# A change to a kernel

A Trainium2 kernel in raw Bass. Each change is traced through the code before it is run; then its result is given, and at the end why.

## The inputs

From the reference program:

~~~python
D_MODEL = 1024
BATCH = 1
SEQ = 256
DEPTH = 1
N_MIXERS = 4
RMS_EPS = 1e-6
N_MOD = 6
SB_HEADS = 16
SB_HEAD_DIM = D_MODEL // SB_HEADS
SB_QBLOCK = 128
GLA_HEADS = 4
GLA_DK = D_MODEL // (2 * GLA_HEADS)
GLA_DV = D_MODEL // GLA_HEADS
GLA_GATE_RANK = 16
GLA_GATE_TAU = 16.0
GLA_CHUNK = 64
GLA_IN = 2 * GLA_HEADS * GLA_DK + 2 * GLA_HEADS * GLA_DV + GLA_GATE_RANK
CONV_WIDTH = 3
DIL_PATTERNS = ((128, 1), (512, 4), (2048, 16))
DIL_GROUPS = len(DIL_PATTERNS)
DIL_HEADS = 8
DIL_HEAD_DIM = 64
DIL_QBLOCK = 128
MOE_GROUPS = 4
MOE_PER_GROUP = 8
MOE_EXPERTS = MOE_GROUPS * MOE_PER_GROUP
MOE_TOPK = 2
MOE_D_FF = D_MODEL // 2
MOE_BLOCK = 128
N_SB = (DEPTH + 3) // N_MIXERS
N_GLA = (DEPTH + 2) // N_MIXERS
N_CONV = (DEPTH + 1) // N_MIXERS
N_DIL = DEPTH // N_MIXERS
CHUNK = 64
M_HEADS = 4
M_HEAD_DIM = D_MODEL // M_HEADS
M_WIDTH = M_HEADS * M_HEAD_DIM
CONV_K = 4
SGU_BLOCK = 128
SGU_GROUPS = 4
SGU_WIDTH = D_MODEL
SGU_GROUP_DIM = SGU_WIDTH // SGU_GROUPS
def setup_inputs(seed=0):
    out = dict(first_inputs(seed))
    for name, value in second_inputs(seed + 1).items():
        if name != "x":
            out[name + "_2"] = value
    return out
def setup_inputs(seed=0):
    import zlib
    import numpy as np
    out = dict(_drawn_inputs(seed))
    spreads = {}
    factors = {'ada_b': 3.695,
     'norm_g': 4.145,
     'moe_b_grp': 8.0,
     'moe_b_exp': 8.0,
     'mlstm_conv_b_2': 8.0,
     'mlstm_b_igate_2': 200.0,
     'mlstm_head_norm_g_2': 4.508,
     'sgu_norm_g_2': 4.004,
     'sgu_norm_b_2': 30.099,
     'ffn2_norm_g_2': 3.111}
    for name, (base, spread) in spreads.items():
        noise = np.random.default_rng([zlib.crc32(name.encode()), seed]).standard_normal(out[name].shape)
        drawn = base * np.exp(spread * noise) if base else spread * noise
        out[name] = __import__('jax').numpy.asarray(drawn.astype(out[name].dtype))
    for name, factor in factors.items():
        out[name] = (out[name] * factor).astype(out[name].dtype)
    return out
~~~

## The kernel

This version passes the check below. Parts that the changes do not touch are left out, as marked.

~~~python
from contextlib import ExitStack
import concourse.bass as bass
from concourse import mybir
FP32 = mybir.dt.float32
INT32 = mybir.dt.int32
F32R = mybir.dt.float32r
ALU = mybir.AluOpType
ACT = mybir.ActivationFunctionType
AX = mybir.AxisListType.X
P = 128
D = 1024
T = 256
NT = T // P
KD = D // P
NB = 512
RMS_EPS = 1e-6
LN_EPS = 1e-5
HEADS, DH = 16, 64
BLK = 3 * P
GROUPS, EXPERTS, FF_E = 4, 32, 512
CAP = 32
EG = P // CAP
NEG = EXPERTS // EG
# ... lines 24 to 27 left out
MH, MD = 4, 256
CONV_K = 4
SG, SGC = 4, 256
RING_A, RING_B, RING_E = 6, 3, 10
# ... lines 32 to 39 left out
class BankPlan:
    def __init__(self):
        self.uses, self.emptied, self.filled, self.turn = {}, [0] * 8, [0] * 8, 0
    def use(self, name, bank=None, fills=1):
        if bank is None:
            bank = self.turn % 8
            self.turn += 1
        self.uses[name] = (bank, self.emptied[bank], self.filled[bank])
        self.emptied[bank] += 1
        self.filled[bank] += fills
def plan_banks():
    plan = BankPlan()
    def transposes(j):
        for tt in range(NT):
# ... lines 54 to 65 left out
        for tt in range(NT):
# ... lines 67 to 79 left out
    plan.turn = 0
# ... lines 81 to 85 left out
    plan.turn = 0
    transposes(1)
    for half in range(2):
        plan.use(("gate2", half), bank=7 - half)
    plan.use(("router", 1), bank=4)
    def ffn(n):
        plan.turn = 0
        for j in range(FF // 256):
            if n and not j:
                for tt in range(NT):
                    plan.use(("tok", tt), bank=tt)
                plan.use(("actT",), bank=4)
            else:
                plan.use(("gate", n, j), bank=2 * (j % 2))
                plan.use(("up", n, j), bank=2 * (j % 2) + 1)
# ... lines 101 to 107 stand in the diff
    for tt in range(NT):
        plan.use(("mv", 0, tt))
    plan.use(("if",))
    for u in range(4):
# ... lines 112 to 124 left out
    for tt in range(NT):
        plan.use(("mv", 1, tt))
    for u in range(4):
        for tt in range(NT):
# ... lines 129 to 134 left out
        for tt in range(NT):
            plan.use(("mo", u, tt))
    for u in range(2):
        for tt in range(NT):
            plan.use(("mgm", u, tt))
    for tt in range(NT):
        for half in range(2):
            plan.use(("sv", tt, half))
    for u in range(2):
        for tt in range(NT):
# ... lines 145 to 147 left out
        for tt in range(NT):
# ... lines 149 to 152 left out
class Chain:
    def __init__(self, engine, sem):
        self.engine, self.sem, self.count = engine, sem, 0
    def step(self, ins):
        self.count += 1
        ins.then_inc(self.sem, 1)
        return self.count
    def link(self, ins):
        self.engine.wait_ge(self.sem, self.step(ins))
    def wait(self, count):
        self.engine.wait_ge(self.sem, count)
def build_program(nc, x_in, c_in, ada_w, ada_b, norm_g, final_g, sb_w_in, sb_w_out, moe_w_grp, moe_b_grp,
# ... lines 165 to 169 left out
    with ctx:
# ... lines 171 to 189 left out
        def sem(name):
            return ctx.enter_context(nc.semaphore(name))
        BASE = -(-nc.sbuf_base // 64) * 64
        TAIL, TAIL_END, REST, REST_END = RING_B * SLOT, RING_A * SLOT, 32792, 53192
# ... lines 194 to 197 left out
        hn = sb("hn", [P, NT, D])
        gain0 = sb("gain0", [P, D])
        gain1 = sb("gain1", [P, D])
        ident = sb("ident", [P, P])
# ... lines 202 to 210 left out
        ss = sb("ss", [P, 7, NT, 2])
        rs = sb("rs", [P, 8, NT])
# ... lines 213 to 216 left out
        wif = sb("wif", [P, KD, 2 * MH])
# ... lines 218 to 221 left out
        rows84 = sb("rows84", [84, P])
        psum = ctx.enter_context(nc.psum_tensor("psum", [P, 8, NB], FP32))
# ... lines 224 to 279 left out
        squares_of = area("squares_of", REST + 11264, NT, D)
        prod = area("prod", REST + 12288, 2, NB)
        def by_gate(b, tt=None):
# ... lines 283 to 298 left out
        wifh, wifl = wifp[:, :, 0, 0:2 * MH], wifp[:, :, 1, 0:2 * MH]
# ... lines 300 to 307 left out
        cols = small[:, 0:84]
# ... lines 309 to 321 left out
        x_in_s, c_in_s, vec_in_s, rt_s, colrow_s, ws_s, if_s, gsg_s, out_s = (sem(n) for n in (
            "x_landed", "c_landed", "vectors_landed", "router_landed", "colrows_landed", "ws_landed", "if_landed",
            "gain_sg_landed", "out_stored"))
        gain_in = [sem(f"gain_landed{i}") for i in range(8)]
# ... lines 326 to 337 left out
        tap_s, wif_s, wif_zero = sem("conv_tap"), sem("wif_split"), sem("wif_cleared")
        c_silu, c_rep = sem("c_silu"), sem("c_rep")
        x_ready, xg_s, var_s, root_s2 = sem("x_ready"), sem("x_times_gain"), sem("x_inverse_mean"), sem("x_inverse_root")
        ss_ready = sem("ss_ready")
# ... lines 342 to 363 left out
        main, over = Experts("moe", 0), Experts("over", RING_A)
# ... lines 365 to 377 left out
        def open_bank(pe, name):
            b, n, _ = uses[name]
            if n:
                pe.wait_ge(bank_free[b], n)
            return psum[:, b, :]
        def filled(ins, name):
            ins.then_inc(bank_full[uses[name][0]], 1)
        def await_full(eng, name, nth=1):
            b, _, f = uses[name]
            eng.wait_ge(bank_full[b], f + nth)
            return psum[:, b, :]
        def emptied(ins, name):
            ins.then_inc(bank_free[uses[name][0]], 1)
# ... lines 391 to 393 left out
        def order_of(j):
            if j == 4:
                return [(tt, half) for half in range(2) for tt in range(NT)]
            return [(tt, half) for tt in range(NT) for half in range(2)]
        def nth_part(j, tt, half):
            return 2 * NT * (j - 2) + order_of(j).index((tt, half)) + 1
        def part_of(t, tt, half):
            return t[:, tt, NB * half:NB * half + NB]
# ... lines 402 to 481 left out
        def raw_half(h):
            n, i, _ = halves[h]
            unit, flat = units_b[n], slot_b(n)
# ... lines 485 to 489 left out
        def split_half(h, part):
            unit, flat = units_b[halves[h][0]], part[split_buffer(h)]
# ... lines 492 to 503 left out
        def early_raw(h):
            flat = slot_a(at_a[early_unit(h)])
# ... lines 506 to 508 left out
        def early_half(h, part):
            flat = part[early_buffer(h)]
# ... lines 511 to 530 left out
        def by_k(flat, k=KD):
# ... lines 532 to 534 left out
        def _(sp):
            def load_k(slot, view, cols, landed):
                dst = by_k(slot)
# ... lines 538 to 556 left out
            for n, unit in enumerate(units_a):
# ... lines 558 to 567 left out
                else:
                    view = {"qkv": sbin_v, "out": sbout_v}[unit[0]]
                    if unit == ("qkv", 0):
                        dst = slot_a(n).rearrange("p (k f n) -> p f k n", k=KD, f=2)
# ... lines 572 to 580 left out
            def expert_rows(u, e, dst, landed):
                dst = dst.rearrange("p (e n) -> p e n", e=2)
# ... lines 583 to 589 left out
            def down_row(n, row, landed):
                g, u = n // UNITS_PER_GROUP, n % UNITS_PER_GROUP
                dst = slots_e[n % RING_E][0].rearrange("p (e k n) -> p e k n", e=2, k=2)
# ... lines 593 to 608 left out
            for n in range(expert_total - 2):
                g, u = n // UNITS_PER_GROUP, n % UNITS_PER_GROUP
                dst, from_ring = slots_e[n % RING_E]
# ... lines 612 to 636 left out
            for n, unit in enumerate(units_b):
# ... lines 638 to 641 left out
                dst, s = slot_b(n), wb_in[n % RING_B]
                if unit[0] == "in":
                    view, j = ffin_v[unit[1]], unit[2]
                    dst = dst.rearrange("p (k w n) -> p k w n", k=KD, w=2)
# ... lines 646 to 648 left out
                elif unit[0] == "down":
                    view, j = ffout_v[unit[1]], unit[2]
                    k = min(4, NF - 4 * j)
                    dst = dst.rearrange("p (k n) -> p k n", k=4)
# ... lines 653 to 666 left out
        def _(pool):
            chain = Chain(pool, pool_s)
# ... lines 669 to 673 left out
            g.memset(eps[:, 0:1], RMS_EPS).then_inc(consts, 1)
            g.memset(eps[:, 1:2], LN_EPS).then_inc(consts, 1)
            chain.wait(last)
# ... lines 677 to 698 left out
            for p in range(PAIRS + 1):
                for i in range(2):
                    h = 2 * p + i
                    if p < PAIRS:
                        pool.wait_ge(z_sp, h + 1)
                        keep_causal(diag(att_sp[:, h % 4, :]), z_spm)
# ... lines 705 to 711 stand in the diff
                m = diag(decay[:, h, :])
                g.affine_select(out=m, in_=m, compare_op=ALU.is_ge, fill=0.0, base=0,
                                pattern=[[0, 2], [1, P]], channel_multiplier=-1).then_inc(dm_s, 1)
            pool.wait_ge(gain_in[5], 16)
# ... lines 716 to 727 left out
        def _(act):
            a = nc.scalar
            chain = Chain(act, act_s)
# ... lines 731 to 738 left out
            def square(i, tt, half):
                await_copied(act, {4: ("down", 0, 2 * tt + half), 5: ("mout", half, tt), 6: ("down", 1, 2 * tt + half)}[i])
                squared[half] = chain.step(a.activation(part_of(hn, tt, half), part_of(x, tt, half), ACT.Square,
                                                        scale=D ** -0.5, accum_out=ss[:, i, tt, half:half + 1]))
                if half == 0:
                    chain.wait(squared[0])
                    squared[0] = chain.step(a.activation(ss[:, i, tt, 0:1], ss[:, i, tt, 0:1], ACT.Identity,
                                                         bias=eps[:, 0:1]))
            def root(i, tt):
                chain.wait(squared[1])
# ... lines 749 to 763 stand in the diff
                    a.activation(ss[:, 2, tt, 1:2], rs[:, 2, tt:tt + 1], ACT.Sqrt).then_inc(root_s2, 1)
            def root_of_variance(n, var):
                a.preload_act_table_set("sqrt_and_others")
                act.wait_ge(var_ready, n + 1)
                a.activation(var, var, ACT.Sqrt, bias=eps[:, 1:2]).then_inc(inv_ready, 1)
            def ada_part(n):
# ... lines 770 to 775 left out
                act.sem_inc(part_s, 1)
# ... lines 777 to 783 left out
            b = await_full(act, ("squares", 0))
            emptied(a.activation(rs_row, b[:, 0:T], ACT.Sqrt, scale=1.0 / D, bias=eps[:, 0:1]), ("squares", 0))
            await_copied(act, ("squares", 0))
            act.sem_inc(root_s, 1)
            def early_high(h, f=None):
# ... lines 789 to 801 left out
                if h:
                    a.activation(early_half(h, ewh), early_raw(h), ACT.Copy).then_inc(early_h, 1)
# ... lines 804 to 814 left out
            for u in range(4):
                early_high(2 * u + 2)
                b = await_full(act, ("qk", u, 0))
                emptied(a.activation(qkT[:, 4 * u:4 * u + 2, :], by_k(b, 2), ACT.Copy,
                                     scale=DH ** -0.5 if u < 2 else 1.0), ("qk", u, 0))
# ... lines 820 to 877 left out
            def expert_copies(it, S):
                act.wait_ge(S.x_full, 2 * it + 2)
                for c in range(4, KD):
                    last = a.activation(m_xT[:, c, :], psum[:, 1, P * (c - 4):P * (c - 4) + P], ACT.Identity,
                                        scale=expert_cols[:, 0, c:c + 1], bias=expert_cols[:, 1, c:c + 1])
# ... lines 883 to 906 left out
            def split_to(limit):
                while given[0] < min(limit, len(halves)):
                    h = given[0]
                    n = halves[h][0]
                    if h == 1:
                        act.wait_ge(main.used, NEG * UNITS_PER_GROUP)
# ... lines 913 to 915 left out
                    src, dst = raw_half(h), split_half(h, wh)
                    if units_b[n] == ("down", units_b[n][1], n_out - 1):
                        assert NF - 4 * (n_out - 1) == 2
                    a.activation(dst, src, ACT.Copy).then_inc(split_h, 1)
                    given[0] += 1
            def split_first(w):
                if w == 0:
                    act.wait_ge(main.used, last_in_ring(RING_B) + 1)
                    act.wait_ge(first_gate_in, 16)
                else:
                    act.wait_ge(wb_in[0], 16)
                a.activation(split_half(0, wh)[:, :, w, :], raw_half(0)[:, :, w, :], ACT.Copy).then_inc(split_h, 1)
                given[0] = 1
            def step(n, *work):
                split_to(first_half[min(n + 1, len(units_b))] + 1)
                for w in work:
                    w()
                split_to(first_half[min(n + 1, len(units_b))] + 2 if n + 1 < len(units_b) else len(halves))
            def high_of_hT(j, tt, half):
                b = await_full(act, ("T", j, tt, half))
                a.activation(hTh[:, 4 * half:4 * half + 4, P * tt:P * tt + P], by_k(b, 4), ACT.Copy).then_inc(hTh_s, 1)
            def ffn(n):
                def silu(j):
                    if n and not j:
                        for tt in range(NT):
                            b = await_full(act, ("tok", tt))
                            a.activation(by_gate(sil, tt), by_gate(b)[:, :, 0, :], ACT.Silu).then_inc(tok_s, 1)
                        return
                    b = await_full(act, ("gate", n, j))
                    if j >= 2:
                        act.wait_ge(prod_s, n * n_in + j - 1)
                    emptied(a.activation(sil[:, j % 2, :], b, ACT.Silu), ("gate", n, j))
                def high(j):
                    if n and not j:
                        b = await_full(act, ("actT",))
                        a.activation(actTh[:, 0:2, :], by_k(b, 2), ACT.Copy).then_inc(act_h, 1)
                        return
                    act.wait_ge(prod_s, n * n_in + j + 1)
# ... lines 954 to 966 stand in the diff
                split_to(first_half[base + n_in + n_out - 1] + (1 if n else 3))
            split_first(0)
            two_norms()
# ... lines 970 to 980 stand in the diff
            a.preload_act_table_set("sqrt_and_others")
            for half in range(2):
                square(4, 0, half)
# ... lines 984 to 992 left out
            act.dma_start(gain0, row(ffn2_norm_g[0])).then_inc(gain_in[6], 16)
# ... lines 994 to 1006 left out
            def tap(n):
# ... lines 1008 to 1010 left out
                for f in range(2):
                    ft = 2 * n + f
                    last = a.activation(conv[:, n % 2, T * f:T * f + T], b[:, T * f:T * f + T], ACT.Identity,
                                        scale=cols[:, 48 + ft:49 + ft], bias=cols[:, 64 + ft:65 + ft])
# ... lines 1015 to 1027 left out
            def decays():
                for i in range(2):
                    await_copied(act, ("Mbc", i))
                    for h in (2 * i, 2 * i + 1):
                        a.activation(decay[:, h, :], decay[:, h, :], ACT.Exp, scale=-1.0).then_inc(d_s, 1)
                await_copied(act, ("Mt",))
                a.activation(small[:, 160:168], small[:, 160:168], ACT.Exp, scale=-1.0).then_inc(em_s, 1)
# ... lines 1035 to 1093 left out
        def _(dve):
            v = nc.vector
            chain = Chain(dve, dve_s)
# ... lines 1097 to 1129 left out
            def ada_col(n):
                a = ADA_ORDER[n]
                b = await_full(dve, ("col", a))
                ins = v.tensor_tensor(acol[:, a, :], b[:, 0:KD], bias_col(a), ALU.add)
                emptied(ins, ("col", a))
                await_copied(dve, ("col", a))
                if a in (SC1, SC2):
                    dst, g = (g1n, vcol[:, 48:56]) if a == SC1 else (g2n, vcol[:, 56:64])
# ... lines 1138 to 1152 left out
            def early_part(h, i):
                dve.wait_ge(early_h, h + 1)
                ks = slice(4 * i, 4 * i + 4)
                ins = v.tensor_tensor(early_half(h, ewl)[:, ks], early_raw(h)[:, ks],
# ... lines 1157 to 1241 left out
            for u in range(2):
                for i in range(2):
                    b = await_full(dve, ("out", u, i))
                    for f in range(2):
# ... lines 1246 to 1248 left out
                        ins = v.scalar_tensor_tensor(xT[:, c, :], b[:, T * (f if c < 7 else 0):][:, 0:T], acol[:, G1, c:c + 1],
# ... lines 1250 to 1266 left out
            def rt(at, *shape):
# ... lines 1268 to 1270 left out
                flat = route[:, at:at + size]
# ... lines 1272 to 1291 left out
            for tt in range(NT):
                ins = v.scalar_tensor_tensor(logit[:, tt, :], b[:, 40 * tt:40 * tt + 36], rs2[:, tt:tt + 1], rbias,
# ... lines 1294 to 1304 left out
            v.tensor_tensor(gl_e, gl, wide(gmax, GROUPS), ALU.subtract).then_inc(r_diff, 1)
# ... lines 1306 to 1311 left out
            v.tensor_tensor(e2, top2, top1, ALU.subtract).then_inc(r_diff, 1)
            first_max(oh2, pm, top2, EXPERTS, t32)
            v.tensor_tensor(chosen, oh1, oh2, ALU.add).then_inc(r_sel, 1)
# ... lines 1315 to 1326 left out
            ins = v.scalar_tensor_tensor(posm, b[:, 0:64].rearrange("p (a n) -> p a n", a=NT), 1.0, chosen,
# ... lines 1328 to 1330 left out
            def expert_steps(g, it, S, steps):
                def per_slot(t):
                    return t[:, :, bass.ds(g * EG, EG)].unsqueeze(3).to_broadcast([P, NT, EG, CAP])
                final = S is main and it == NEG - 1
# ... lines 1335 to 1337 left out
                v.tensor_tensor(m_sel, slots, per_slot(posm if S is main else posm_over), ALU.is_equal).then_inc(S.steps, 1)
                dve.wait_ge(S.steps, steps)
                v.tensor_tensor(m_wsel, m_sel, per_slot(gw), ALU.mult).then_inc(S.sel, 1)
                dve.wait_ge(S.x_full, 2 * it + 1)
# ... lines 1342 to 1344 left out
                last.then_inc(S.xv, 1)
                dve.wait_ge(S.x_full, 2 * it + 2)
                v.tensor_copy(m_wT, psum[:, 3, 0:T].rearrange("p (a n) -> p a n", a=NT)).then_inc(S.xv, 1)
                dve.wait_ge(S.sg, it + 1)
                await_units(dve, S, it, KD)
                v.tensor_tensor(m_h.rearrange("p (c q) -> p q c", c=KF_E), m_sg.rearrange("p (q c) -> p q c", c=KF_E),
                                psum[:, 5, :].rearrange("p (q c) -> p q c", c=KF_E), ALU.mult).then_inc(S.h, 1)
                await_units(dve, S, it, UNITS_PER_GROUP)
                await_copied(dve, ("gate2", 1))
# ... lines 1354 to 1366 stand in the diff
            for g in range(NEG - 1):
                if g == 1:
                    link(v.tensor_copy(posm_over, posm))
                    dve.wait_ge(r_done, 1)
                    longest = dve.value_load(maxcount, min_val=0, max_val=T)
                expert_steps(g, g, main, g + 1)
            with dve.If(longest > CAP):
                dve.sem_inc(over.acc, 1)
                with dve.Fori(0, ROUNDS - 1) as r:
                    with dve.If(longest > (r + 1) * CAP):
                        v.tensor_scalar(posm_over, posm_over, float(-CAP), None, ALU.add).then_inc(over.steps, 1)
                        with dve.Fori(0, NEG) as g:
                            expert_steps(g, r * NEG + g, over, r * (NEG + 1) + g + 2)
                    dve.end_ifs()
# ... lines 1381 to 1387 stand in the diff
                while given[0] < min(limit, len(halves)):
                    h = given[0]
                    dve.wait_ge(split_h, h + 2)
                    v.tensor_tensor(split_half(h, wl), raw_half(h), split_half(h, wh).bitcast(FP32), ALU.subtract)\
                     .then_inc(split_l, 1)
                    given[0] += 1
            def split_first(w):
                dve.wait_ge(split_h, w + 1)
                v.tensor_tensor(split_half(0, wl)[:, :, w, :], raw_half(0)[:, :, w, :],
                                split_half(0, wh).bitcast(FP32)[:, :, w, :], ALU.subtract).then_inc(split_l, 1)
                given[0] = 1
            def step(n, *work):
                split_to(first_half[min(n + 1, len(units_b))] + 1)
                for w in work:
                    w()
                split_to(first_half[min(n + 1, len(units_b))] + 2 if n + 1 < len(units_b) else len(halves))
            def rest_of_hT(j, tt, half):
                name = ("T", j, tt, half)
                b = bank(name)
                dve.wait_ge(hTh_s, nth_part(j, tt, half))
                sl = (slice(None), slice(4 * half, 4 * half + 4), slice(P * tt, P * tt + P))
                emptied(v.tensor_tensor(hTl[sl], by_k(b, 4), hTh[sl].bitcast(FP32), ALU.subtract), name)
            def ffn(n):
                def product(j):
                    if n and not j:
                        for tt in range(NT):
                            b = await_full(dve, ("tok", tt))
                            dve.wait_ge(tok_s, tt + 1)
                            emptied(v.tensor_tensor(by_gate(prod, tt), by_gate(sil, tt), by_gate(b)[:, :, 1, :],
                                                    ALU.mult), ("tok", tt))
                        for tt in range(NT):
                            await_copied(dve, ("tok", tt))
                        dve.sem_inc(prod_s, 1)
                        return
                    await_copied(dve, ("gate", n, j))
                    b = await_full(dve, ("up", n, j))
                    if j >= 2:
                        dve.wait_ge(rest_s, n * n_in + j - 1)
                    emptied(v.tensor_tensor(prod[:, j % 2, :], sil[:, j % 2, :], b, ALU.mult), ("up", n, j))
                    await_copied(dve, ("up", n, j))
                    dve.sem_inc(prod_s, 1)
                def rest(j):
                    dve.wait_ge(act_h, n * n_in + j + 1)
                    if n and not j:
                        emptied(v.tensor_tensor(actTl[:, 0:2, :], by_k(bank(("actT",)), 2),
                                                actTh[:, 0:2, :].bitcast(FP32), ALU.subtract), ("actT",))
                        await_copied(dve, ("actT",))
                        dve.sem_inc(rest_s, 1)
# ... lines 1436 to 1445 stand in the diff
                split_to(first_half[base + n_in + n_out - 1] + (1 if n else 3))
            def down(n, tt, half):
                name = ("down", n, 2 * tt + half)
# ... lines 1449 to 1481 stand in the diff
            down(0, 1, 0)
            rest_of_hT(3, 0, 0)
            rest_of_hT(3, 0, 1)
            down(0, 1, 1)
            norm(4, gain0, 1)
            for half in range(2):
                rest_of_hT(3, 1, half)
# ... lines 1489 to 1497 left out
            def gates_in():
                dve.wait_ge(if_s, 48)
# ... lines 1500 to 1502 left out
                ins = v.tensor_tensor(gates, b[:, 0:16].rearrange("p (a n) -> p a n", a=NT),
# ... lines 1504 to 1509 left out
                v.scalar_tensor_tensor(lf, gates[:, :, MH:], 0.0, fabs3, ALU.min, ALU.subtract).then_inc(lf_s, 1)
            def conv_pair(u):
                for k in range(1, CONV_K):
                    for i in range(2):
# ... lines 1514 to 1518 left out
                        for f in range(2):
# ... lines 1520 to 1522 left out
                            ins = v.scalar_tensor_tensor(o, b[:, T * f:T * f + T - k], w, o, ALU.mult, ALU.add)
# ... lines 1524 to 1528 left out
                    if k < CONV_K - 1:
                        chain.wait(taps[1])
            taps = [0, 0]
            def running():
# ... lines 1533 to 1535 left out
                v.tensor_tensor(u8, gates[:, :, 0:MH], b8, ALU.subtract).then_inc(u_s, 1)
# ... lines 1537 to 1617 left out
            def spatial_out():
                for tt in range(NT):
                    for half in range(2):
                        b = await_full(dve, ("sv", tt, half))
                        for i in range(2):
                            s = 2 * half + i
                            part = zu[:, tt, SGC * s:SGC * s + SGC]
                            ins = v.scalar_tensor_tensor(part, b[:, SGC * i:SGC * i + SGC], cols[:, 80 + s:81 + s],
                                                         part, ALU.add, ALU.mult)
                        emptied(ins, ("sv", tt, half))
            def merge(u):
                sl = slice(NB * u, NB * u + NB)
                for tt in range(NT):
# ... lines 1631 to 1633 left out
                    ins = v.tensor_tensor(hn[:, tt, sl], hn[:, tt, sl], zu[:, tt, sl], ALU.add)
# ... lines 1635 to 1690 left out
        def _(pe):
            t = nc.tensor
            def keep_busy(b, n):
                for _ in range(n):
                    t.matmul(b[:, 0:P], ident, ident, start=True, stop=True, skip_group_check=True)
# ... lines 1696 to 1726 left out
            def product(dst, stationary, moving, first, final):
                (sh, sl), (mh, ml) = stationary, moving
                t.matmul(dst, sh, mh, start=first, stop=False, skip_group_check=True)
                t.matmul(dst, sh, ml, start=False, stop=False, skip_group_check=True)
                return t.matmul(dst, sl, mh, start=False, stop=final, skip_group_check=True)
# ... lines 1732 to 1777 left out
            def ada_col(n):
# ... lines 1779 to 1781 left out
                cols = b[:, 0:KD].rearrange("p (h q) -> p q h", h=2)
# ... lines 1783 to 1820 left out
            for p in range(PAIRS + 2):
# ... lines 1822 to 1825 left out
                if p < PAIRS:
# ... lines 1827 to 1833 left out
                    for i, (q, k, b) in enumerate(heads):
                        last = t.matmul(b[:, T:BLK], k[:, P:T], q[:, P:T], start=False, stop=True,
                                        skip_group_check=True)
                        filled(last, ("z", 2 * p + i))
                if 1 <= p <= PAIRS:
                    for g in (2 * p - 2, 2 * p - 1):
# ... lines 1840 to 1842 left out
                        last = t.matmul(b[:, P:T], neg_ones, s[:, T:BLK], start=False, stop=True,
                                        skip_group_check=True)
# ... lines 1845 to 1938 left out
            def expert_group(it, S, steps):
                pe.wait_ge(S.acc, it + 1)
# ... lines 1941 to 1947 left out
                pe.wait_ge(S.sel, it + 1)
                for tt in range(NT):
                    last = t.transpose(psum[:, 3, P * tt:P * tt + P],
                                       m_wsel[:, tt].rearrange("p e s -> p (e s)"), ident)
                last.then_inc(S.x_full, 1)
                if S is main and isinstance(it, int) and it == 0:
                    for name in (("logits",), ("router", 1)):
# ... lines 1955 to 1960 stand in the diff
                        if S is main:
                            n = it * UNITS_PER_GROUP + v
                            flat = slots_e[n % RING_E][0]
                            pe.wait_ge(we_in[n % RING_E], landed_count(n))
                        else:
                            flat = slot_a(v)
                            front = 32 * len(range(v % RING_A, NA, RING_A))
                            pe.wait_ge(wa_in[v % RING_A], it * 32 + (front + 16 * (v // RING_A + 1)))
# ... lines 1969 to 1973 left out
                for u in range(0, 0 if merged else KD, 2):
                    w, i = landed_units(u, 4), u // 2 % 2
                    if u == 4:
                        pe.wait_ge(S.xa, it + 1)
# ... lines 1978 to 1986 left out
                if merged:
                    for i in range(2):
                        w = landed_units(EG * i, KD)
                        for k in range(KD):
                            if i == 0 and k == 4:
                                pe.wait_ge(S.xa, it + 1)
# ... lines 1993 to 1997 left out
                pe.wait_ge(S.h, it + 1)
                for f in range(KF_E):
                    last = t.transpose(psum[:, 2, P * f:P * f + P], m_h[:, P * f:P * f + P], ident)
                last.then_inc(S.hT_full, 1)
                pe.wait_ge(S.hT, it + 1)
                if S is main and isinstance(it, int) and it == 0:
# ... lines 2004 to 2011 stand in the diff
                        if S is main and it == NEG - 1 and f == KF_E - 1:
                            for row_in in last_row:
                                pe.wait_ge(row_in, 16)
                        for half in range(2):
                            for e in range(EG):
                                last = t.matmul(psum[CAP * e:CAP * e + CAP, 6 + half, :],
# ... lines 2018 to 2022 left out
                if merged:
                    w = landed_units(KD, KF_E)
                    for f in range(KF_E):
                        for half in range(2):
                            for e in range(EG):
                                last = t.matmul(psum[CAP * e:CAP * e + CAP, 6 + half, :], m_hT[:, f, CAP * e:CAP * e + CAP],
                                                w[e][:, f, NB * half:NB * half + NB], start=(f == 0), stop=(f == KF_E - 1))
                                if f == KF_E - 1 and half == 1:
                                    last.then_inc(S.used, 1)
                for tt in range(NT):
                    for half in range(2):
# ... lines 2034 to 2040 stand in the diff
                    longest = pe.value_load(maxcount, min_val=0, max_val=T)
                expert_group(g, main, g + 1)
            with pe.If(longest > CAP):
                pe.sem_inc(over.used, RING_A)
                with pe.Fori(0, ROUNDS - 1) as r:
                    with pe.If(longest > (r + 1) * CAP):
                        with pe.Fori(0, NEG) as g:
                            expert_group(r * NEG + g, over, r * (NEG + 1) + g + 2)
                    pe.end_ifs()
            pe.end_ifs()
# ... lines 2051 to 2062 stand in the diff
                for tt in range(NT):
                    for f in range(2):
                        if tt == 0:
                            taken_halves.append(next_half())
# ... lines 2067 to 2087 left out
            def ffn(n):
                for j in range(n_in):
# ... lines 2090 to 2093 left out
                    for f in range(2):
# ... lines 2095 to 2097 left out
                        for i, kind in enumerate(("gate", "up")):
                            if h == 0 and i == 1:
                                pe.wait_ge(split_l, 2)
                            for k in range(KD):
                                if j == f == i == 0 and k % 4 == 0:
                                    await_hT(2, k // 4)
                                last = product(banks[i][:, T * f:T * f + T], (uh[:, k, i, :], ul[:, k, i, :]),
# ... lines 2105 to 2110 stand in the diff
                    uh, ul = by_k(weights[0], 2), by_k(weights[1], 2)
                    tok, col = slice(P * tt, P * tt + P), slice(NB * half, NB * half + NB)
                    last = product(banks[2 * tt + half], (actTh[:, c, tok], actTl[:, c, tok]),
                                   (uh[:, c % 2, col], ul[:, c % 2, col]), c == 0, c == NF - 1)
                    if c == NF - 1:
                        filled(last, ("down", n, 2 * tt + half))
# ... lines 2117 to 2155 left out
            pe.wait_ge(wif_s, 2)
# ... lines 2157 to 2200 left out
            for u in range(4):
# ... lines 2202 to 2206 left out
                for i in range(2):
                    q, k = mqkT[:, 2 * h + i, :], mqkT[:, KD + 2 * h + i, :]
                    t.matmul(b[:, 0:T], k[:, 0:P], q, start=(i == 0), stop=(i == 1), skip_group_check=True)
                    last = t.matmul(b[:, T:BLK], k[:, P:T], q[:, P:T], start=False, stop=(i == 1),
                                    skip_group_check=True)
# ... lines 2212 to 2276 left out
~~~

## The check

Each version is built for the chip and then run in the instruction-level simulator with its race detector on. The run must end, and the outputs must be finite and agree with the reference within bounds. A version can fail by a data race, a semaphore race, a deadlock, NaN or inf, wrong values, a read of memory that it has not written, or a refusal by the build. The simulator fills memory that was never written with NaN and refuses most reads of bytes that still belong to an earlier tile.

## Change 1, to the kernel above

~~~diff
--- before.py
+++ after.py
@@ -101,7 +101,7 @@
         for i in range(4):
             plan.use(("down", n, i), bank=4 + i)
     transposes(2)
-    plan.use(("cols",))
+    plan.use(("cols",), bank=4)
     ffn(0)
     plan.turn = 0
     transposes(3)
@@ -705,7 +705,7 @@
                     if p >= 1:
                         pool.wait_ge(z_a, h - 2 + 1)
                         keep_causal(diag(att_a[:, (h - 2) % 4, :]), z_am)
-            pool.wait_ge(x_ready, NT)
+            pool.wait_ge(xg_s, NT)
             g.memset(wifp.bitcast(FP32), 0.0).then_inc(wif_zero, 1)
             for h in range(MH):
                 pool.wait_ge(d_s, h + 1)
@@ -749,15 +749,15 @@
                 a.activation(rs[:, i, tt:tt + 1], ss[:, i, tt, 1:2], ACT.Sqrt, bias=ss[:, i, tt, 0:1])\
                  .then_inc(rs_ready, 1)
             def two_norms():
+                def squares(i, tt, src):
+                    return a.activation(squares_of[:, tt, :].rearrange("p (a n) -> p a n", a=2), src, ACT.Square,
+                                        scale=D ** -0.5, accum_out=ss[:, i, tt, 0:1])
                 for tt in range(NT):
-                    act.wait_ge(x_ready, tt + 1)
-                    a.activation(squares_of[:, tt, :], x[:, tt, :], ACT.Square, scale=D ** -0.5,
-                                 accum_out=ss[:, 2, tt, 0:1]).then_inc(ss_ready, 1)
-                for tt in range(NT):
+                    act.wait_ge(main.c_full, 2 * NT * NEG - NT * (1 - tt))
+                    squares(2, tt, psum[:, 2 * tt:2 * tt + 2, :]).then_inc(ss_ready, 1)
                     act.wait_ge(xg_s, tt + 1)
                     act.wait_ge(ss_ready, tt + 1)
-                    chain.link(a.activation(squares_of[:, tt, :], hn[:, tt, :], ACT.Square, scale=D ** -0.5,
-                                            accum_out=ss[:, 3, tt, 0:1]))
+                    chain.link(squares(3, tt, x[:, tt, :].rearrange("p (a n) -> p a n", a=2)))
                     act.wait_ge(var_s, tt + 1)
                     a.activation(rs[:, 3, tt:tt + 1], ss[:, 3, tt, 0:1], ACT.Sqrt, scale=rs[:, 2, tt:tt + 1],
                                  bias=eps[:, 0:1]).then_inc(rs_ready, 1)
@@ -954,13 +954,23 @@
                     a.activation(actTh[:, 2 * j:2 * j + 2, :], by_k(prod[:, j % 2, :], 2), ACT.Copy)\
                      .then_inc(act_h, 1)
                 base = at_b["in", n, 0]
-                a.preload_act_table_set("silu_and_others")
+                def beside(j):
+                    if n == j == 0:
+                        b = await_full(act, ("cols",))
+                        emptied(a.activation(cols, b[:, 0:84], ACT.Copy), ("cols",))
+                    elif n == 0 and j == 1:
+                        act.wait_ge(if_s, 48)
+                        act.wait_ge(wif_zero, 1)
+                        a.activation(wifh, wif, ACT.Copy).then_inc(wif_s, 1)
+                if n:
+                    a.preload_act_table_set("silu_and_others")
                 step(base)
                 if n == 0:
-                    act.wait_ge(x_ready, 2 * NT)
+                    a.preload_act_table_set("silu_and_others")
+                    act.wait_ge(xg_s, NT)
                     act.dma_start(gain0, row(mix_norm_g[0])).then_inc(gain_in[4], 16)
                 for j in range(n_in):
-                    step(base + j + 1, lambda: silu(j), lambda: high(j - 1) if j else None)
+                    step(base + j + 1, lambda: silu(j), lambda: high(j - 1) if j else None, lambda: beside(j))
                 high(n_in - 1)
                 for j in range(1, n_out - 2):
                     step(base + n_in + j)
@@ -970,11 +980,6 @@
             for tt, half in order_of(2):
                 high_of_hT(2, tt, half)
             split_first(1)
-            b = await_full(act, ("cols",))
-            emptied(a.activation(cols, b[:, 0:84], ACT.Copy), ("cols",))
-            act.wait_ge(if_s, 48)
-            act.wait_ge(wif_zero, 1)
-            a.activation(wifh, wif, ACT.Copy).then_inc(wif_s, 1)
             act.dma_start(gain1, row(head_g[0])).then_inc(gain_in[5], 16)
             ffn(0)
             mix0 = at_b["mix", "v", 0]
@@ -1354,13 +1359,13 @@
                 for half in range(2):
                     sl = slice(NB * half, NB * half + NB)
                     v.tensor_tensor(m_y[:, sl], psum[:, 6 + half, :], g2b[:, sl], ALU.mult).then_inc(S.y, 1)
+                if final:
+                    return
                 for tt in range(NT):
                     for half in range(2):
                         dve.wait_ge(S.c_full, 2 * NT * it + (2 * tt + half + 1))
                         part = x[:, tt, NB * half:NB * half + NB]
                         last = v.tensor_tensor(part, part, psum[:, 2 * tt + half, :], ALU.add)
-                    if final and tt == 0:
-                        last.then_inc(x_ready, 1)
                 last.then_inc(S.acc, 1)
                 dve.wait_ge(S.acc, it + 2)
             dve.sem_inc(main.acc, 1)
@@ -1381,7 +1386,6 @@
             dve.end_ifs()
             dve.sem_inc(over_done, 1)
             expert_steps(NEG - 1, NEG - 1, main, NEG)
-            dve.sem_inc(x_ready, 1)
             dve.wait_ge(gain_in[2], 16)
             given = [0]
             def split_to(limit):
@@ -1436,10 +1440,18 @@
                         return
                     v.tensor_tensor(actTl[:, 2 * j:2 * j + 2, :], by_k(prod[:, j % 2, :], 2),
                                     actTh[:, 2 * j:2 * j + 2, :].bitcast(FP32), ALU.subtract).then_inc(rest_s, 1)
+                def beside(j):
+                    if n:
+                        return
+                    if j < NT:
+                        v.tensor_scalar(x[:, j, :], x[:, j, :], ss[:, 2, j, 1:2], None, ALU.mult).then_inc(x_ready, 1)
+                    elif j == NT:
+                        dve.wait_ge(wif_s, 1)
+                        v.tensor_tensor(wifl, wif, wifh.bitcast(FP32), ALU.subtract).then_inc(wif_s, 1)
                 base = at_b["in", n, 0]
                 step(base)
                 for j in range(n_in):
-                    step(base + j + 1, lambda: product(j), lambda: rest(j - 1) if j else None)
+                    step(base + j + 1, lambda: product(j), lambda: rest(j - 1) if j else None, lambda: beside(j))
                 rest(n_in - 1)
                 for j in range(1, n_out - 2):
                     step(base + n_in + j)
@@ -1449,33 +1461,40 @@
                 b = await_full(dve, name)
                 part = part_of(x, tt, half)
                 emptied(v.scalar_tensor_tensor(part, b, 0.5, part, ALU.mult, ALU.add), name)
-            for tt in range(NT):
-                v.tensor_tensor(hn[:, tt, :], x[:, tt, :], gain0, ALU.mult).then_inc(xg_s, 1)
-            for tt in range(NT):
+            def by_halves(flat):
+                return flat.rearrange("p (a n) -> p a n", a=2)
+            def times_gain(tt):
+                dve.wait_ge(main.c_full, 2 * NT * NEG - NT * (1 - tt))
+                v.tensor_tensor(by_halves(x[:, tt, :]), psum[:, 2 * tt:2 * tt + 2, :], by_halves(gain0), ALU.mult)\
+                 .then_inc(xg_s, 1)
+            def inverse_mean(tt):
                 dve.wait_ge(ss_ready, tt + 1)
                 link(v.tensor_scalar(rs[:, 2, tt:tt + 1], ss[:, 2, tt, 0:1], RMS_EPS, None, ALU.add))
                 v.reciprocal(rs[:, 2, tt:tt + 1], rs[:, 2, tt:tt + 1]).then_inc(var_s, 1)
-            split_first(0)
-            dve.wait_ge(gain_in[3], 16)
-            for tt in range(NT):
+            def twice_normed(tt):
                 dve.wait_ge(rs_ready, root_count(3, tt))
                 link(v.reciprocal(rs[:, 3, tt:tt + 1], rs[:, 3, tt:tt + 1]))
                 dve.wait_ge(root_s2, tt + 1)
                 link(v.tensor_tensor(rs[:, 3, tt:tt + 1], rs[:, 3, tt:tt + 1], ss[:, 2, tt, 1:2], ALU.mult))
                 for half in range(2):
-                    v.scalar_tensor_tensor(part_of(hn, tt, half), part_of(hn, tt, half), rs[:, 3, tt:tt + 1],
+                    v.scalar_tensor_tensor(part_of(hn, tt, half), part_of(x, tt, half), rs[:, 3, tt:tt + 1],
                                            gain1[:, NB * half:NB * half + NB], ALU.mult, ALU.mult).then_inc(hn_ready, 1)
-            for tt, half in order_of(2):
-                rest_of_hT(2, tt, half)
+            dve.wait_ge(gain_in[3], 16)
+            times_gain(0)
+            inverse_mean(0)
+            times_gain(1)
+            dve.wait_ge(xg_s, NT)
+            twice_normed(0)
+            inverse_mean(1)
+            split_first(0)
+            twice_normed(1)
+            for half in range(2):
+                for tt in range(NT):
+                    rest_of_hT(2, tt, half)
             split_first(1)
-            for tt in range(NT):
-                v.scalar_tensor_tensor(x[:, tt, :], x[:, tt, :], ss[:, 2, tt, 1:2], gain0, ALU.mult, ALU.mult)\
-                 .then_inc(x_ready, 1)
-            dve.wait_ge(wif_s, 1)
-            v.tensor_tensor(wifl, wif, wifh.bitcast(FP32), ALU.subtract).then_inc(wif_s, 1)
             ffn(0)
             dve.wait_ge(gain_in[4], 16)
-            dve.wait_ge(x_ready, 2 * NT)
+            dve.wait_ge(x_ready, NT)
             for half in range(2):
                 down(0, 0, half)
             norm(4, gain0, 0)
@@ -1955,6 +1974,7 @@
                         await_copied(pe, name)
                 pe.wait_ge(S.xv, 2 * it + 1)
                 merged = S is over or whole(it)
+                final = S is main and not merged and it == NEG - 1
                 def landed_units(u, rows):
                     units = []
                     for v in range(u, u + (EG if merged else 2)):
@@ -2004,8 +2024,14 @@
                     for half in range(2):
                         await_copied(pe, ("gate2", half))
                 for u in range(0, 0 if merged else KF_E, 2):
-                    if S is main and isinstance(it, int) and it == NEG - 1:
-                        keep_busy(psum[:, 0, :], 6 if u == 0 else 18)
+                    if final and u == 0:
+                        pe.wait_ge(S.xv, 2 * it + 2)
+                        for tt in range(NT):
+                            for half in range(2):
+                                t.matmul(psum[:, 2 * tt + half, :], ident, part_of(x, tt, half),
+                                         start=True, stop=False, skip_group_check=True)
+                    elif final:
+                        keep_busy(psum[:, 5, :], 18)
                     w = landed_units(KD + u, 2)
                     for kk in range(2):
                         f = u + kk
@@ -2034,7 +2060,7 @@
                         if tt == 0:
                             pe.wait_ge(S.y, 2 * it + (half + 1))
                         t.matmul(psum[:, 2 * tt + half, :], m_wT[:, tt, :], m_y[:, NB * half:NB * half + NB],
-                                 start=True, stop=True).then_inc(S.c_full, 1)
+                                 start=not final, stop=True, skip_group_check=final).then_inc(S.c_full, 1)
             for g in range(NEG - 1):
                 if g == 1:
                     pe.wait_ge(r_done, 1)
@@ -2051,12 +2077,10 @@
             pe.wait_ge(over_done, 1)
             expert_group(NEG - 1, main, NEG)
             keep_busy(psum[:, 7, :], 16)
-            pe.wait_ge(main.acc, NEG + 1)
             for tt, half in order_of(2):
                 turn(2, tt, half, 2 if (tt, half) == (0, 0) else 1)
-            pe.wait_ge(colrow_s, 48)
-            b = open_bank(pe, ("cols",))
-            filled(t.transpose(b[:, 0:84], rows84, ident[0:84, 0:84]), ("cols",))
+            pe.wait_ge(xg_s, NT)
+            pe.wait_ge(ss_ready, NT)
             def unit_by_tokens():
                 banks = [open_bank(pe, ("tok", tt)) for tt in range(NT)]
                 taken_halves = []
@@ -2105,6 +2129,10 @@
                                                (hTh[:, k, :], hTl[:, k, :]), k == 0, k == KD - 1)
                             if f == 1:
                                 filled(last, (kind, n, j))
+                            if n == j == f == i == 0:
+                                pe.wait_ge(colrow_s, 48)
+                                b = open_bank(pe, ("cols",))
+                                filled(t.transpose(b[:, 0:84], rows84, ident[0:84, 0:84]), ("cols",))
                         half_done(h, last)
                 banks = [open_bank(pe, ("down", n, i)) for i in range(4)]
                 def down(c, tt, half, weights):
~~~

### Trace

1. The hunks, in order.
- Plan: `("cols",)` is pinned to bank 4.
- Pool: the `wifp` clear waits on `xg_s` instead of `x_ready`.
- ACT `two_norms`: the first squares read PSUM banks 2tt and 2tt+1 after `main.c_full`; the second squares read `x`.
- ACT `ffn`: `beside` takes over the `cols` and `wifh` copies, the silu preload moves, and the `gain0` reload waits on `xg_s`.
- DVE experts: the last group returns before adding into `x`, and two `x_ready` increments go.
- DVE `ffn`: `beside` scales `x` and writes `wifl`.
- DVE norm: `times_gain`, `inverse_mean`, `twice_normed`; the `hTl` order changes.
- PE: the last group seeds banks 0 to 3 with `x` through `ident` and the combine matmuls accumulate; `keep_busy` moves to bank 5; the `main.acc` wait goes; waits on `xg_s` and `ss_ready` come before `ffn(0)`; the `cols` transpose moves into the first gate unit.

2. Bank of `cols`. If the left-out body of `transposes` makes NT*2 = 4 turn-based uses, `transposes(1)` takes banks 0-3, then `gate2` takes 7 and 6, `router` takes 4, and `transposes(2)` takes 4-7. Old `cols` then fell on bank 0, which now holds live sums. In bank 4 the order is T(2), `cols`, `down`. PE opens them in that order, and `ffn` resets `turn`, so later numbering stays. ACT empties `cols` in `beside(0)`, before the `down` banks need it. That transpose writes between two products of other banks and does not replace `last`, so `half_done(h, last)` keeps its instruction.

3. Are banks 0-3 free when the seed writes them? Bank 0 was read by DVE (`S.xv` at 2*it+1). Bank 1 was read by ACT's `m_xT` copies (`S.xa`). Bank 2 is covered by `pe.wait_ge(S.hT, it + 1)`. Bank 3 needs the `m_wT` copy, and the new `S.xv` wait at 2*it+2 names it; DVE makes that copy before `m_h`, so there is no cycle. For it=7 the values are 15 and 16, matching two increments per group.

4. Is the accumulation sound? Each seed is one 512-column fp32 matmul with start=True over all 128 partitions of one bank. Until the combine, PE writes only banks 5, 6 and 7. The Trainium skill's PSUM page says that a later matmul without `first_mm` adds where the bit is set, and that the bits are cleared per bank × quadrant. The combine uses start=False for `final`, so the bank holds x plus the expert sum. `ident` as stationary gives x itself. Both sides need the same `final`: DVE's is main and it==7, PE's also needs `not merged`. `whole` is left out, though the old unmerged loop already treated it == NEG-1.

5. Is `x` current when seeded? PE enters the group after `S.acc` at it+1 = 8: one initial increment and seven groups. Overflow rounds lie before `over_done`. `main.acc` 9 is no longer reached, and its printed waiter is removed.

6. `c_full` values. Eight groups of four matmuls give 32. For tt=0 the wait is 32-2=30, after banks 0 and 1; for tt=1 it is 32. PE matmuls complete in order, so the reads of `x` by the seeds are over before `times_gain` overwrites `x`.

7. DVE and ACT reads of one bank pair. After `c_full` 30, ACT runs `squares(2, 0, psum[:, 0:2, :])` and DVE runs `times_gain(0)` on the same banks; banks 2 and 3 repeat this at 32. Does any line order the two? None printed does. Both are reads, so no byte depends on their order. The skill's PSUM page nevertheless counts reads by two different engines in one bank and quadrant as a collision on silicon. Whether the simulator reports read against read is not settled by the printed lines. This remains the chief exposure.

8. Are later writes to banks 0-3 ordered after those reads? PE waits `xg_s` 2 and `ss_ready` 2 before `ffn(0)`, which covers DVE's and ACT's reads. T(2) goes to banks 4-7 meanwhile. Bank 5 was read for `m_h` before `S.h`; 6 and 7 were read before the `S.y` waits. `keep_busy` in 5 follows `S.h`.

9. Norm chain. ACT waits `xg_s` tt+1 before reading `x`, and `ss_ready` before rewriting `squares_of`. DVE waits `xg_s` 2, then `rs_ready` and `root_s2`, before `twice_normed(0)`. ACT's tt=1 work needs `var_s` 2, from `inverse_mean(1)`, which follows. ACT's first split precedes `two_norms`, so DVE's `split_first(0)` has its increment. No cycle appears. `hn` gets x·gain0·rs3·gain1 as before, since `x` already holds x·gain0.

10. `x` rescaling. `beside(0)` and `beside(1)` multiply x·gain0 by `ss[:, 2, j, 1:2]`, the old product without a second gain. ACT's last read of `x` precedes `rs_ready`, on which DVE has waited. `x_ready` reaches 2 and the remaining wait is NT=2. `gain0` is reloaded only after `xg_s` 2, its last reader here.

11. `squares_of` and `wifp` storage. ACT formerly started after DVE's tt=0 add, itself behind `c_full` 30, while PE could still run tt=1; the same buffers are live now. DVE's expert work is ordered through `S.y` and PE. Pool's `xg_s` 2 implies `c_full` 32, as `x_ready` 2 did.

12. `wif` and `hTl`. ACT writes `wifh` in `beside(1)` after `if_s` 48 and `wif_zero`; DVE writes `wifl` at j=2 after `wif_s` 1. The `if_s` loads were needed before `ffn(0)` earlier, and Pool's clear waits for `xg_s` 2, which DVE raises before `ffn(0)`, so neither is behind it. DVE's order (0,0),(1,0),(0,1),(1,1) waits `hTh_s` 1, 3, 2, 4. ACT's increments do not depend on DVE's order, and each part has its own bank.

13. Operands: `times_gain` has one PSUM input, shapes [P,2,512] agree, and ACT's PSUM read is 1024 elements, within its limit.

14. Weighing. Data order, counts and arithmetic close in the printed lines. The riskiest new accesses are the paired reads of banks 0-3: they exclude later PE writes by `pe.wait_ge(xg_s, NT)` and `pe.wait_ge(ss_ready, NT)`, but not each other. Being two reads, they probably do not trip the check, so a pass is forecast, with a bank conflict as the main alternative.

Verdict before the run: it passes the check (chance of passing: 66 in 100).

### Result

The version failed with a data race.

~~~text
PsumBankConflict: PSUM bank conflict (core 0): Activation READ(psum) and the earlier DVE READ(psum) both use PSUM bank 0, partitions 0-31, and nothing orders them: the earlier instruction is DVE instruction #264 and engine Activation is only synchronized with DVE instructions through #263.
Prior Instruction I-2569 : DVE TensorTensor wait:S[moe_combined_full]>=30 out=[dt.float32@x_49_set:[[2048, 128], [1, 1024]]] in=[dt.float32@psum_set:[[4096, 128], [1, 1024]], dt.float32@gain0_51_set:[[1024, 128], [1, 1024]]] op=AluOpType.mult  update:S[x_times_gain]++1
Current Instruction I-1278 : ACT Activation wait:S[moe_combined_full]>=30 out=[dt.float32@squares_of_114_set:[[2048, 128], [1, 1024]], dt.float32@ss_63_set+8:[[28, 128], [1, 1]]] in=[dt.float32@psum_set:[[4096, 128], [1, 1024]], 0, 0.03125, 0] func=ActivationFunctionType.Square  update:S[ss_ready]++1
~~~

## Trying a fix

Step 7 found this: ACT's `squares(2, 0, ...)` (I-1278) and DVE's `times_gain(0)` (I-2569, DVE #264) both wait only for `moe_combined_full` 30 and read bank 0. ACT is synchronized through #263, so it must await `xg_s` first; tt=1 needs the same.

~~~diff
--- before.py
+++ after.py
@@ -755,6 +755,6 @@
                 for tt in range(NT):
                     act.wait_ge(main.c_full, 2 * NT * NEG - NT * (1 - tt))
+                    act.wait_ge(xg_s, tt + 1)
                     squares(2, tt, psum[:, 2 * tt:2 * tt + 2, :]).then_inc(ss_ready, 1)
-                    act.wait_ge(xg_s, tt + 1)
                     act.wait_ge(ss_ready, tt + 1)
                     chain.link(squares(3, tt, x[:, tt, :].rearrange("p (a n) -> p a n", a=2)))
~~~

Each `times_gain(tt)` now completes before ACT reads its two banks, for both tiles. DVE reaches `times_gain(0)` without ACT's squares, and `times_gain(1)` needs only `ss_ready` 1, so no cycle forms. No count changes. The remaining risk is a later fault that this stop hid, in the moved `cols` and `wifp` work or in left-out storage; a pass is likelier. Chance of passing: 83 in 100.

The patched version passed the check.

The pass confirms that ordering ACT's first squares after `times_gain(tt)` cures the fault; the patched version was not run on a chip. "must await `xg_s` first" is too strong: DVE awaiting ACT's read would also order the pair. "`times_gain(1)` needs only `ss_ready` 1" leaves out its `main.c_full` wait at 32. Given up is the overlap of the two reads within a tile; the seeds and combine stay.

## Why change 1 failed

By the Trainium skill's PSUM page, ScalarE and VectorE may not access one bank × quadrant at once, read against read included. On a chip, overlapping reads, which the shared release makes likely, would raise `PSUM_COLLISION` with status 1004, and readers mostly get wrong data. Before the change ACT squared `x` in SBUF, and DVE alone read the combined sums in these banks.

The trace in hindsight. Step 7 found the exact pair, then left it open: "Whether the simulator reports read against read is not settled by the printed lines." Step 14 turned that into "Being two reads, they probably do not trip the check". It was assumed that a checker cares only about accesses that can change bytes. Step 7's "Both are reads, so no byte depends on their order" leaves out overlap, in which colliding reads on a chip can return wrong data. The stated check names data races without exempting reads, and the page cited in step 7 says that every ScalarE-read with VectorE-read case on one bank × quadrant raised the error. The two identical `main.c_full` waits, with the `xg_s` wait below the ACT read, were enough to forecast a data race.

Step 9 checked the chain only for data and cycles. It is loose in saying that "ACT's tt=1 work needs `var_s` 2": the root does, but the two squares do not. The count of 30 in step 6 is right. The patched version passed, so no second fault showed.

To carry over. When a change makes another engine read or write PSUM, look for waits that order its accesses against the other engines' accesses to the same bank and quadrant. A shared wait on the producer does not order two readers against each other, and read against read is still a conflict.
